# A change to a kernel

A Trainium2 kernel in Tile. Each change is traced through the code before it is run; then its result is given, and at the end why.

## The inputs

From the reference program:

~~~python
D_MODEL = 2048
BATCH = 1
SEQ = 256
DEPTH = 1
DIL_PAIRS = ((128, 1), (512, 4), (2048, 16))
N_GROUPS = len(DIL_PAIRS)
A_HEADS = 8
A_HEAD_DIM = 128
A_WIDTH = A_HEADS * A_HEAD_DIM
A_SPAN = 128
A_BLOCK = 128
G_HEADS = 4
G_DK = D_MODEL // 2
G_DV = D_MODEL
G_HK = G_DK // G_HEADS
G_HV = G_DV // G_HEADS
G_RANK = 16
G_TAU = 16.0
G_CHUNK = 64
N_BUCKETS = 32
MAX_DIST = 2048
D_FF = 5632
CONV_W = 3
LN_EPS = 1e-5
ALPHA = (2 * DEPTH) ** 0.25
BETA = (8 * DEPTH) ** -0.25
IN_SIZES = (A_WIDTH,) * (3 * N_GROUPS) + (G_DK, G_DK, G_DV, G_DV, G_RANK, D_MODEL, D_MODEL)
IN_COLS = sum(IN_SIZES)
kernel_name = 'hybrid_dilated_gla_convffn'
_drawn_inputs = setup_inputs
def setup_inputs(seed: int = 0) -> dict:
    key = jax.random.key(seed)
    ks = jax.random.split(key, 20)
    def nrm(k, shape, scale):
        return jax.random.normal(k, shape, jnp.float32) * scale
    L = DEPTH
    return {
        'x': nrm(ks[0], (BATCH, SEQ, D_MODEL), 1.0),
        'w_in': nrm(ks[1], (L, D_MODEL, IN_COLS), D_MODEL ** -0.5),
        'gla_gate_w': nrm(ks[2], (L, G_RANK, G_DK), G_RANK ** -0.5),
        'gla_gate_b': nrm(ks[3], (L, G_DK), 0.1),
        'gla_norm_g': 1.0 + nrm(ks[4], (L, G_HV), 0.02),
        'w_proj_a': nrm(ks[5], (L, A_WIDTH, D_MODEL), A_WIDTH ** -0.5),
        'w_proj_b': nrm(ks[6], (L, G_DV, D_MODEL), G_DV ** -0.5),
        'w_out': nrm(ks[7], (L, D_MODEL, D_MODEL), BETA * D_MODEL ** -0.5),
        'rel_bias': nrm(ks[8], (N_BUCKETS, N_GROUPS * A_HEADS), 0.5),
        'ln1_g': 1.0 + nrm(ks[9], (L, D_MODEL), 0.02),
        'ln1_b': nrm(ks[10], (L, D_MODEL), 0.02),
        'ffn_w_gate': nrm(ks[11], (L, D_MODEL, D_FF), D_MODEL ** -0.5),
        'ffn_w_up': nrm(ks[12], (L, D_MODEL, D_FF), D_MODEL ** -0.5),
        'ffn_conv_w': nrm(ks[13], (L, CONV_W, D_FF), CONV_W ** -0.5),
        'ffn_conv_b': nrm(ks[14], (L, D_FF), 0.02),
        'ffn_w_down': nrm(ks[15], (L, D_FF, D_MODEL), BETA * D_FF ** -0.5),
        'ln2_g': 1.0 + nrm(ks[16], (L, D_MODEL), 0.02),
        'ln2_b': nrm(ks[17], (L, D_MODEL), 0.02),
    }
def setup_inputs(seed=0):
    import zlib
    import numpy as np
    out = dict(_drawn_inputs(seed))
    spreads = {}
    factors = {'gla_gate_w': 3.372,
     'gla_gate_b': 8.0,
     'gla_norm_g': 23.999,
     'ln1_g': 2.671,
     'ln1_b': 2.724,
     'ffn_conv_b': 8.0,
     'ln2_g': 8.409,
     'ln2_b': 8.202,
     'rel_bias': 3.457}
    for name, (base, spread) in spreads.items():
        noise = np.random.default_rng([zlib.crc32(name.encode()), seed]).standard_normal(out[name].shape)
        drawn = base * np.exp(spread * noise) if base else spread * noise
        out[name] = __import__('jax').numpy.asarray(drawn.astype(out[name].dtype))
    for name, factor in factors.items():
        out[name] = (out[name] * factor).astype(out[name].dtype)
    return out
~~~

## The kernel

This version passes the check below.

~~~python
import math
from contextlib import ExitStack
import numpy as np
import concourse.bass as bass
import concourse.tile as tile
from concourse import mybir
from concourse._compat import with_exitstack
from concourse.masks import make_identity
F32 = mybir.dt.float32
F32R = mybir.dt.float32r
AF = mybir.ActivationFunctionType
ALU = mybir.AluOpType
AX = mybir.AxisListType
P = 128
S = 256
D = 2048
NH = 8
HD = 128
GH = 4
DFF = 5632
NF = DFF // P
RANK = 16
CH = 64
DILS = (1, 4, 16)
SPAN = 128
NBUCKET = 32
MAXDIST = 2048
EPS = 1e-5
ALPHA = 2.0 ** 0.25
TAU = 16.0
NEG = -1e30
FSPLIT = (20, 20, 4)
C_GQ = 9216
C_GK = C_GQ + 1024
C_GV = C_GK + 1024
C_GR = C_GV + 2048
C_GL = C_GR + 2048
C_MA = C_GL + RANK
C_MB = C_MA + D
P_GB = 0
P_NG = 8
P_L1G = 12
P_L1B = 28
P_CW = 44
P_CB = P_CW + 3 * NF
NPAR = P_CB + NF
@with_exitstack
def hybrid_layer(ctx: ExitStack, tc: tile.TileContext, wp, xt, wgl, gw, par, relb, onehot, ln2, out):
    nc = tc.nc
    cpool = ctx.enter_context(tc.tile_pool(name="cpool", bufs=1))
    wpool = ctx.enter_context(tc.tile_pool(name="wpool", bufs=2))
    bpool = ctx.enter_context(tc.tile_pool(name="bpool", bufs=1))
    tpool = ctx.enter_context(tc.tile_pool(name="tpool", bufs=2))
    psm = ctx.enter_context(tc.tile_pool(name="psm", bufs=4, space=bass.MemoryType.PSUM))
    psx = ctx.enter_context(tc.tile_pool(name="psx", bufs=4, space=bass.MemoryType.PSUM))
    dpool = ctx.enter_context(tc.tile_pool(name="dpool", bufs=1, space=bass.MemoryType.DRAM))
    ACT_LN_EXP = "natural_log_exp_and_others"
    def act_set(name, after):
        with tc.issue_after(after.ins):
            nc.scalar.preload_act_table_set(name)
    loaded = nc.scalar.preload_act_table_set(ACT_LN_EXP)
    n_blk = [0]
    def blk(name, dt=F32):
        n_blk[0] += 1
        return bpool.tile([P, 512], dt, tag="blk", name=f"{name}_{n_blk[0]}", bufs=NBLK)
    def tmp(name, dt=F32):
        n_blk[0] += 1
        return tpool.tile([P, S], dt, tag="tmp", name=f"{name}_{n_blk[0]}", bufs=NTMP)
    def big(name, shape, dt=F32):
        n_blk[0] += 1
        return tpool.tile([P, *shape], dt, tag="big", name=f"{name}_{n_blk[0]}", bufs=7)
    def few(name, n, bufs=4):
        n_blk[0] += 1
        return tpool.tile([P, n], F32, tag=name, name=f"{name}_{n_blk[0]}", bufs=bufs)
    def bank(name):
        n_blk[0] += 1
        return psx.tile([P, 512], F32, tag="psx", name=f"{name}_{n_blk[0]}")
    def mbank(name):
        n_blk[0] += 1
        return psm.tile([P, 512], F32, tag="psm", name=f"{name}_{n_blk[0]}")
    one = cpool.tile([P, 1], F32, name="one")
    nc.vector.memset(one, 1.0)
    eps = cpool.tile([P, 1], F32, name="eps")
    nc.gpsimd.memset(eps, EPS)
    n_piece = [0]
    def split(hi, lo, src, engine=nc.vector):
        nc.scalar.activation(hi, src, AF.Copy)
        engine.tensor_tensor(lo, src, hi.bitcast(F32), op=ALU.subtract)
    def piece_in_blocks(i, on_pool=None):
        ws = []
        if on_pool is not None:
            raws = wpool.tile([P, 2048], F32, tag="raw", name=f"raw_{i}", bufs=3)
            nc.sync.dma_start(raws, wp[i])
        for c in range(4):
            cols = slice(c * 512, (c + 1) * 512)
            if on_pool is None:
                raw = blk("braw")
                nc.sync.dma_start(raw, wp[i, :, cols])
            else:
                raw = raws[:, cols]
            ws.append((blk("bhi", F32R), blk("blo", F32R)))
            split(*ws[-1], raw, nc.gpsimd if c in (on_pool or ()) else nc.vector)
        return ws
    def piece(before=(None,)):
        i = n_piece[0]
        n_piece[0] += 1
        raw = wpool.tile([P, 2048], F32, tag="raw", name=f"raw_{i}", bufs=3)
        hi = wpool.tile([P, 2048], F32R, tag="whi", name=f"whi_{i}")
        lo = wpool.tile([P, 2048], F32R, tag="wlo", name=f"wlo_{i}")
        n = 2048 // len(before)
        for k, f in enumerate(before):
            if f is not None:
                f()
            c = slice(k * n, (k + 1) * n)
            nc.sync.dma_start(raw[:, c], wp[i, :, c])
            split(hi[:, c], lo[:, c], raw[:, c])
        return hi, lo
    side = []
    def pump(n=1):
        for _ in range(n):
            if side:
                side.pop(0)()
    def drain():
        while side:
            side.pop(0)()
    def xtiles(name):
        return [bpool.tile([P, 4, 512], F32R, tag="xhl", name=f"{name}_{j}", bufs=4) for j in range(4)]
    X = xtiles("x")
    def load_x(j):
        def f():
            xr = blk("xraw")
            nc.sync.dma_start(xr, xt[:, j * 512 : (j + 1) * 512])
            k = slice(2 * (j % 2), 2 * (j % 2) + 2)
            xv = xr.rearrange("p (k t) -> p k t", k=2)
            split(X[j // 2][:, k, :S], X[j // 2][:, k, S:], xv)
        return f
    def xkc(xs, kc):
        return xs[kc // 4][:, kc % 4, :]
    def b_tile(name, parts, opnd, nk):
        ps = mbank(name)
        for kc in range(nk):
            hi, lo = parts(kc)
            xo = opnd(kc)
            nc.tensor.matmul(ps, hi, xo, start=(kc == 0), stop=False)
            nc.tensor.matmul(ps[:, S:], lo, xo[:, :S], start=False, stop=(kc == nk - 1))
        return ps
    def b16(name, opnd, cuts=1):
        hi, lo = piece((None,) * cuts)
        sl = lambda kc: (hi[:, kc * P : (kc + 1) * P], lo[:, kc * P : (kc + 1) * P])
        return b_tile(name, sl, opnd, 16)
    def b16_three(names, opnd, second):
        by_cols = lambda hi, lo: lambda kc: [a[:, kc * P : (kc + 1) * P] for a in (hi, lo)]
        ws = [by_cols(*piece((None,) * 4))]
        by_blk = lambda b: lambda kc: [a[:, (kc % 4) * P : (kc % 4 + 1) * P] for a in b[kc // 4]]
        ws.append(by_blk(second))
        ws.append(by_blk(piece_in_blocks(n_piece[0] + 1, (0, 1))))
        n_piece[0] += 2
        pss = [mbank(n) for n in names]
        for kc in range(16):
            xo = opnd(kc)
            for w, ps in zip(ws, pss):
                h, l = w(kc)
                nc.tensor.matmul(ps, h, xo, start=(kc == 0), stop=False)
                nc.tensor.matmul(ps[:, S:], l, xo[:, :S], start=False, stop=(kc == 15))
        return pss
    def halves(a):
        return a.rearrange("p (a c) -> p a c", a=2)
    def evacuate(name, pss, parts=False):
        out = []
        for ps in pss:
            if parts:
                two = blk(name, F32R), blk(name, F32R)
                split(*two, ps)
                out.append(two)
            else:
                out.append(blk(name))
                nc.scalar.activation(out[-1], ps, AF.Copy)
        return out
    def b_sum(ps, dst):
        a = tmp("pa")
        nc.scalar.activation(a, ps[:, :S], AF.Copy)
        nc.vector.tensor_tensor(dst, ps[:, S:], a, op=ALU.add)
    def a_part(ps, xo, hi, lo, t, first, last):
        xh = xo[:, t * P : (t + 1) * P]
        xl = xo[:, S + t * P : S + (t + 1) * P]
        nc.tensor.matmul(ps, xh, hi, start=first, stop=False)
        nc.tensor.matmul(ps, xh, lo, start=False, stop=False)
        nc.tensor.matmul(ps, xl, hi, start=False, stop=last)
    def a_chunk(name, opnd, nk, first=None, n_pump=1):
        pss = [mbank(f"{name}_t{t}") for t in range(2)]
        for k0 in range(0, nk, 4):
            hi, lo = piece(first(k0 // 4)) if first else piece()
            for k in range(4):
                kc = k0 + k
                w = slice(k * 512, (k + 1) * 512)
                for t in range(2):
                    a_part(pss[t], opnd(kc), hi[:, w], lo[:, w], t, kc == 0, kc == nk - 1)
            pump(n_pump)
        return pss
    def a_pair_by_half(name, opnd, second):
        hi, lo = piece()
        n_piece[0] += 1
        cols = [slice(k * 512, (k + 1) * 512) for k in range(4)]
        pcs = [[(hi[:, c], lo[:, c]) for c in cols], second]
        pss = [[mbank(f"{name}_t{t}") for t in range(2)] for _ in pcs]
        for t in range(2):
            for ws, ps in zip(pcs, pss):
                for k in range(4):
                    a_part(ps[t], opnd(k), *ws[k], t, k == 0, k == 3)
        return pss
    xop = lambda kc: xkc(X, kc)
    ident = cpool.tile([P, P], F32, name="ident")
    make_identity(nc, ident)
    prm = cpool.tile([P, NPAR], F32, name="prm")
    nc.gpsimd.dma_start(prm, par)
    pc = lambda c: prm[:, c : c + 1]
    ones = cpool.tile([P, P], F32, name="ones")
    nc.gpsimd.memset(ones, 1.0)
    rmask = cpool.tile([P, 512], F32, name="rmask")
    nc.gpsimd.memset(rmask, 1.0)
    nc.gpsimd.memset(rmask.rearrange("p (c t) -> p c t", t=CH)[:, :, 0:1], 0.0)
    gbufs = []
    for i in range(3):
        g = cpool.tile([P, S + 2], F32, name=f"gbuf{i}")
        nc.gpsimd.memset(g[:, 0:2], 0.0)
        gbufs.append(g)
    bvs = dpool.tile([NH, 3, 384], F32, name="bvs")
    bvd = dpool.tile([NH, 3, 32, 384], F32, name="bvd")
    rb = cpool.tile([NBUCKET + 1, 24], F32, name="rb")
    nc.sync.dma_start(rb, relb)
    def distances(g):
        o = blk("oh")[: NBUCKET + 1, :384]
        nc.sync.dma_start(o, onehot[:, g * 384 : (g + 1) * 384])
        def f():
            pb = bank("pbias")
            nc.tensor.matmul(pb[:NH, :384], rb[:, g * NH : (g + 1) * NH], o, start=True, stop=True)
            bv = blk("bv")
            nc.vector.tensor_copy(bv[:NH, :384], pb[:NH, :384])
            nc.sync.dma_start(bvs[:, g], bv[:NH, :384])
        return f
    def copies():
        nc.sync.dma_start(bvd, bvs[:, :, None, :].to_broadcast([NH, 3, 32, 384]))
    side.extend([lambda: None] * 4 + [distances(g) for g in range(3)] + [copies])
    scale = HD ** -0.5
    YA = [None] * NH
    def attend(h, qk, vs, hp, hv):
        st = {}
        def bias():
            T = big("bias", (3, S))
            r = bvd[h]
            for q in range(0, P, 32):
                src = bass.AP(r.tensor, r.offset + 127 - q, [[383, 32], [32 * 384, 3], [1, S]])
                nc.gpsimd.dma_start(T[q : q + 32], src)
            st["T"] = T
        def scores(g):
            def f():
                if not g:
                    st["s"] = blk("s0")[:, :384], big("s1", (768,))
                q, k = (x[hp] for x in qk[g])
                for t in range(2):
                    n = (t + 1) * P
                    ps = bank("ps")
                    nc.tensor.matmul(ps[:, : 2 * n], q[:, t * P : (t + 1) * P], halves(k)[:, :, :n], start=True, stop=False)
                    nc.tensor.matmul(ps[:, n : 2 * n], q[:, S + t * P : S + (t + 1) * P], k[:, :n], start=False, stop=True)
                    s = st["s"][t][:, g * n : (g + 1) * n]
                    for part, rest in ((ps[:, n : 2 * n], st["T"][:, g, S - n :]), (ps[:, :n], s)):
                        nc.vector.scalar_tensor_tensor(s, part, scale, rest, op0=ALU.mult, op1=ALU.add)
            return f
        def soft(t):
            def f():
                s = st["s"][t]
                nm = few("nm", 1)
                nc.vector.tensor_reduce(nm, s, axis=AX.X, op=ALU.max, negate=True)
                l = few("l", 1)
                nc.scalar.activation(s, s, AF.Exp, bias=nm, accum_out=l)
                rl = few("rl", 1)
                nc.vector.reciprocal(rl, l)
                nc.vector.tensor_scalar_mul(s, s, rl)
            return f
        def turn(g):
            def f():
                pt = bank("ppt")
                s0, s1 = st["s"]
                nc.tensor.transpose(pt[:, 0:P], s0[:, g * P : (g + 1) * P], ident)
                for kt in range(2):
                    c = g * S + kt * P
                    nc.tensor.transpose(pt[:, (kt + 1) * P : (kt + 2) * P], s1[:, c : c + P], ident)
                p = big("pT", (2, 384), F32R)
                split(p[:, 0], p[:, 1], pt[:, :384])
                st["p", g] = p
            return f
        def mix(g):
            def f():
                if not g:
                    st["po"] = bank("po")
                po, p = st["po"], st["p", g]
                v0, v1 = ([a[:, hv * P : (hv + 1) * P] for a in vs[g][t]] for t in range(2))
                nc.tensor.matmul(po, v0[0], p[:, :, :S], start=(g == 0), stop=False)
                nc.tensor.matmul(po[:, S:], v0[1], p[:, 0, :S], start=False, stop=False)
                nc.tensor.matmul(halves(po)[:, :, P:], v1[0], p[:, :, S:], start=False, stop=False)
                nc.tensor.matmul(po[:, S + P :], v1[1], p[:, 0, S:], start=False, stop=(g == 2))
                if g == 2:
                    f32 = tmp("yaf")
                    b_sum(po, f32)
                    y = blk("ya", F32R)
                    split(y[:, :S], y[:, S:], f32)
                    YA[h] = y
            return f
        return bias, [scores(g) for g in range(3)], [soft(0), soft(1), turn(0), turn(1), mix(0), turn(2), mix(1), mix(2)]
    def both(a, b):
        for x, y in zip(a, b):
            side.extend([x, y])
    for half in range(2):
        vs = []
        for g in range(3):
            starts = None
            if half == 0 and g == 0:
                starts = lambda j: [load_x(2 * j), None, load_x(2 * j + 1), None]
            with tc.issue_after(loaded.ins):
                pss = a_chunk("v", xop, 16, starts, n_pump=1 + half)
            vs.append(evacuate("v", pss, parts=True))
        for pr in range(2):
            qk = []
            st = [attend(4 * half + 2 * pr + j, qk, vs, j, 2 * pr + j) for j in range(2)]
            for g in range(3):
                two = []
                for which in range(2):
                    hl = []
                    for j in range(2):
                        ps = b16("qk", xop)
                        f = tmp("qkf")
                        b_sum(ps, f)
                        hl.append(blk("qk", F32R))
                        split(hl[j][:, :S], hl[j][:, S:], f)
                        pump()
                    two.append(hl)
                qk.append(two)
                if not g:
                    both(st[0][:1], st[1][:1])
                both(st[0][1][g : g + 1], st[1][1][g : g + 1])
            both(st[0][2], st[1][2])
    GK, GQ, GV = [], [], []
    for dst in (GK, GQ):
        for h in range(GH):
            b = blk("gqk")
            for j in range(2):
                ps = b16("gqk", xop)
                b_sum(ps, b[:, j * S : (j + 1) * S])
                pump(2)
            dst.append(b)
    drain()
    glr = tmp("glr")
    nc.gpsimd.dma_start(glr, wgl)
    glh = tmp("glh", F32R)
    gll = tmp("gll", F32R)
    split(glh, gll, glr)
    places = [slice(r, r + RANK) for r in (0, 32, 64)]
    stack = slice(0, 64 + RANK)
    gws = []
    for j in range(2):
        w = blk("gws")
        nc.gpsimd.memset(w[stack], 0.0)
        for r in places:
            nc.gpsimd.dma_start(w[r], gw[:, j * 512 : (j + 1) * 512])
        gws.append(blk("gwp", F32R))
        nc.scalar.activation(gws[j][stack], w[stack], AF.Copy)
        r = places[1]
        nc.vector.tensor_tensor(gws[j][r], w[r], gws[j][r].bitcast(F32), op=ALU.subtract)
    gl = tmp("gl")
    nc.gpsimd.memset(gl[stack], 0.0)
    pg = bank("pgl")
    for kc in range(16):
        w = slice(kc * RANK, (kc + 1) * RANK)
        xo = xop(kc)
        nc.tensor.matmul(pg[:RANK], glh[:, w], xo, start=(kc == 0), stop=False)
        nc.tensor.matmul(pg[:RANK, S:], gll[:, w], xo[:, :S], start=False, stop=(kc == 15))
    nc.scalar.activation(gl[:RANK], pg[:RANK, :S], AF.Copy)
    nc.vector.tensor_tensor(gl[:RANK], pg[:RANK, S:], gl[:RANK], op=ALU.add)
    for r in places[1:]:
        nc.sync.dma_start(gl[r], gl[:RANK])
    glp = tmp("glp", F32R)
    nc.scalar.activation(glp[stack], gl[stack], AF.Copy)
    r = places[2]
    nc.vector.tensor_tensor(glp[r], gl[r], glp[r].bitcast(F32), op=ALU.subtract)
    O = [None] * 8
    def gla(h):
        st = {}
        def gate():
            pz = bank("pz")
            z = blk("gz")
            for j in range(2):
                dt = 2 * h + j
                c = slice(j * S, (j + 1) * S)
                nc.tensor.matmul(pz[:, c], gws[h // 2][stack, (dt % 4) * P : (dt % 4 + 1) * P], glp[stack], start=True, stop=True)
                nc.scalar.activation(z[:, c], pz[:, c], AF.Identity, bias=pc(P_GB + dt))
            a = blk("ga")
            nc.scalar.activation(a, z, AF.Abs)
            nc.scalar.activation(a, a, AF.Exp, scale=-1.0)
            nc.scalar.activation(a, a, AF.Ln, bias=one)
            nc.vector.scalar_tensor_tensor(z, z, 0.0, a, op0=ALU.min, op1=ALU.subtract)
            c = blk("gc")
            nc.vector.tensor_tensor_scan(c, rmask, z, 0.0, op0=ALU.mult, op1=ALU.add)
            st["c"] = c
        def decay():
            c = st["c"]
            e1 = blk("ge1")
            nc.scalar.activation(e1, c, AF.Exp, scale=1.0 / TAU)
            e2 = blk("ga")
            nc.scalar.activation(e2, c, AF.Exp, scale=-1.0 / TAU)
            c4 = c.rearrange("p (n t) -> p n t", t=CH)
            d = blk("gz")
            d4 = d.rearrange("p (n t) -> p n t", t=CH)
            last = c4[:, :, CH - 1 : CH].to_broadcast([P, 8, CH])
            nc.vector.tensor_tensor(d4, last, c4, op=ALU.subtract)
            nc.scalar.activation(d, d, AF.Exp, scale=1.0 / TAU)
            st["e1"], st["e2"], st["e3"] = e1, e2, d
        def keys():
            q, k = GQ[h], GK[h]
            e1, e2, e3 = st["e1"], st["e2"], st["e3"]
            nc.vector.scalar_tensor_tensor(q, q, 256.0 ** -0.5, e1, op0=ALU.mult, op1=ALU.mult)
            xk = [big("xk", (2, 3, 2, CH)) for _ in range(2)]
            grp = lambda g: xk[g // 3][:, :, g % 3]
            v = lambda a: a.rearrange("p (j n t) -> p j n t", j=2, t=CH)
            k4, i4, n4, e14 = v(k), v(e2), v(e3), v(e1)
            tt = lambda o, a, b: nc.vector.tensor_tensor(o, a, b, op=ALU.mult)
            tt(grp(0), k4[:, :, 0:2], i4[:, :, 0:2])
            tt(grp(3), k4[:, :, 2:4], i4[:, :, 2:4])
            nc.scalar.activation(grp(1)[:, :, 1], grp(0)[:, :, 1], AF.Copy)
            nc.scalar.activation(grp(4)[:, :, 1], grp(3)[:, :, 1], AF.Copy)
            tt(grp(1)[:, :, 0], k4[:, :, 0], n4[:, :, 0])
            tt(grp(2)[:, :, 1], k4[:, :, 1], n4[:, :, 1])
            tt(grp(4)[:, :, 0], k4[:, :, 2], n4[:, :, 2])
            l1 = e14[:, :, 1, CH - 1 : CH].to_broadcast([P, 2, CH])
            l2 = e14[:, :, 2, CH - 1 : CH].to_broadcast([P, 2, CH])
            tt(grp(2)[:, :, 0], grp(1)[:, :, 0], l1)
            qx = tmp("qx")
            q4, qx4 = v(q), qx.rearrange("p (j n t) -> p j n t", j=2, t=CH)
            nc.scalar.activation(qx4[:, :, 0], q4[:, :, 2], AF.Copy)
            tt(qx4[:, :, 1], q4[:, :, 3], l2)
            st["qx"] = qx
            st["xk"] = xk
        def att():
            xk, q, qx = st["xk"], GQ[h], st["qx"]
            pa = bank("patt")
            for grp, c, n, col in ((0, 0, 1, 0), (1, 1, 1, 64), (2, 2, 2, 128), (3, 2, 1, 256), (4, 3, 1, 320)):
                for j in range(2):
                    x = qx[:, j * P : (j + 1) * P] if n == 2 else q[:, j * S + c * CH : j * S + (c + 1) * CH]
                    nc.tensor.matmul(
                        pa[:, col : col + n * CH],
                        xk[grp // 3][:, j, grp % 3].rearrange("p a t -> p (a t)"),
                        x, start=(j == 0), stop=(j == 1),
                    )
            a = blk("att")
            nc.scalar.activation(a[:, :384], pa[:, :384], AF.Copy)
            av = a.rearrange("p (b c) -> p b c", b=2)[:, :, :P]
            nc.gpsimd.affine_select(
                av, av, [[0, 2], [1, P]], ALU.is_ge, 0.0, base=0, channel_multiplier=-1
            )
            st["a"] = a
        def outs():
            a = st["a"]
            pos, sqs = [], []
            for pr in range(2):
                po = bank("pgo")
                for j in range(2):
                    e = slice((2 * pr + j) * P, (2 * pr + j + 1) * P)
                    nc.tensor.matmul(po[:, j * S : (j + 1) * S], GV[h][0][:, e], a[:, :S], start=True, stop=False)
                    nc.tensor.matmul(po[:, j * S + P : (j + 1) * S], GV[h][1][:, e], a[:, S:384], start=False, stop=True)
                sq = blk("sq")
                nc.scalar.activation(sq, po, AF.Square)
                pos.append(po)
                sqs.append(sq)
            nc.vector.tensor_tensor(sqs[0], sqs[0], sqs[1], op=ALU.add)
            ss = tmp("pa")
            nc.vector.tensor_tensor(ss, sqs[0][:, :S], sqs[0][:, S:], op=ALU.add)
            pn = bank("pn")
            nc.tensor.matmul(pn[:, :S], ones, ss, start=True, stop=True)
            rs = tmp("rs")
            nc.scalar.activation(rs, pn[:, :S], AF.Ln, scale=1.0 / 512, bias=eps)
            nc.scalar.activation(rs, rs, AF.Exp, scale=-0.5)
            rb2 = rs[:, None, :].to_broadcast([P, 2, S])
            for pr in range(2):
                o = blk("o")
                nc.vector.tensor_tensor(
                    o.rearrange("p (j t) -> p j t", j=2), pos[pr].rearrange("p (j t) -> p j t", j=2), rb2, op=ALU.mult
                )
                O[2 * h + pr] = o
        return [gate, decay, keys, att], outs
    for h in range(GH):
        stages, o = gla(h)
        side.extend(stages)
        GV.append(evacuate("gv", a_chunk("gv", xop, 16, n_pump=2)))
        side.append(o)
    drain()
    YP = []
    yop = lambda kc: YA[kc]
    for i in range(8):
        hi, lo = piece()
        b = blk("yp")
        for j in range(2):
            sl = lambda kc, j=j: (
                hi[:, kc * S + j * P : kc * S + (j + 1) * P],
                lo[:, kc * S + j * P : kc * S + (j + 1) * P],
            )
            ps = b_tile("yp", sl, yop, 8)
            b_sum(ps, b[:, j * S : (j + 1) * S])
        YP.append(b)
    OB = []
    for e in range(16):
        ps = b16("gr", xop)
        g = tmp("gr")
        b_sum(ps, g)
        sg = tmp("sg")
        nc.scalar.activation(sg, g, AF.Sigmoid)
        nc.vector.scalar_tensor_tensor(sg, sg, pc(P_NG + e % 4), g, op0=ALU.mult, op1=ALU.mult)
        j = slice((e % 2) * S, (e % 2 + 1) * S)
        nc.vector.tensor_tensor(sg, sg, O[e // 2][:, j], op=ALU.mult)
        o = blk("ob", F32R)
        split(o[:, :S], o[:, S:], sg)
        OB.append(o)
    YH = []
    oop = lambda kc: OB[kc]
    for d in range(16):
        j = slice((d % 2) * S, (d % 2 + 1) * S)
        y = tmp("y")
        for br in range(2):
            ps = b16("m", xop)
            m = tmp("gr")
            b_sum(ps, m)
            sg = tmp("sg")
            gated = nc.scalar.activation(sg, m, AF.Sigmoid)
            if br == 0:
                nc.vector.tensor_tensor(y, sg, YP[d // 2][:, j], op=ALU.mult)
            else:
                pb = b16("pb", oop)
                yb = tmp("yb")
                b_sum(pb, yb)
                nc.vector.tensor_tensor(yb, yb, sg, op=ALU.mult)
                nc.vector.tensor_tensor(y, y, yb, op=ALU.add)
        o = blk("yh", F32R)
        split(o[:, :S], o[:, S:], y)
        YH.append(o)
    act_set(ACT_LN_EXP, gated)
    R = []
    s1 = blk("s12")
    cen = tmp("cen")
    hop = lambda kc: YH[kc]
    r_of = lambda d: R[d // 2][:, (d % 2) * S : (d % 2 + 1) * S]
    def residual(d):
        if d % 2 == 0:
            R.append(blk("r"))
        xo = xop(d)
        r = r_of(d)
        nc.gpsimd.tensor_tensor(r, xo[:, :S].bitcast(F32), xo[:, S:].bitcast(F32), op=ALU.add)
        if d:
            nc.vector.scalar_tensor_tensor(r, r, ALPHA, cen, op0=ALU.mult, op1=ALU.subtract)
    for d in range(16):
        if d == 8:
            up0 = piece_in_blocks(n_piece[0] + 9)
        if d == 0:
            residual(0)
        r = r_of(d)
        ps = b16("wo", hop, 4 if d == 15 else 1)
        if d == 0:
            nc.vector.scalar_tensor_tensor(r, r, ALPHA, ps[:, :S], op0=ALU.mult, op1=ALU.add)
            nc.vector.tensor_tensor(r, r, ps[:, S:], op=ALU.add)
            pm = bank("pcen")
            nc.tensor.matmul(pm[:, :S], ones, r, start=True, stop=True)
            nc.scalar.activation(cen, pm[:, :S], AF.Copy, scale=1.0 / P)
            nc.vector.tensor_tensor(r, r, cen, op=ALU.subtract)
            nc.vector.tensor_copy(s1[:, :S], r)
            nc.scalar.activation(s1[:, S:], r, AF.Square)
            residual(1)
            residual(2)
            continue
        if d < 14:
            residual(d + 2)
        nc.vector.tensor_tensor(r, r, ps[:, :S], op=ALU.add)
        nc.vector.tensor_tensor(r, r, ps[:, S:], op=ALU.add)
        sq = tmp("sg")
        nc.scalar.activation(sq, r, AF.Square)
        if d < 15:
            nc.gpsimd.tensor_tensor(s1[:, :S], s1[:, :S], r, op=ALU.add)
            nc.gpsimd.tensor_tensor(s1[:, S:], s1[:, S:], sq, op=ALU.add)
    pn = [bank("pln") for _ in range(2)]
    for p, c in zip(pn, (0, S)):
        nc.tensor.matmul(p[:, :S], ones, s1[:, c : c + S], start=True, stop=False)
    nc.tensor.matmul(pn[0][:, :S], ones, r, start=False, stop=True)
    summed = nc.tensor.matmul(pn[1][:, :S], ones, sq, start=False, stop=True)
    m2 = tmp("m2")
    nc.scalar.activation(m2, pn[0][:, :S], AF.Square, scale=1.0 / D)
    mu = tmp("mu")
    nc.scalar.activation(mu, pn[0][:, :S], AF.Copy, scale=1.0 / D)
    nc.vector.scalar_tensor_tensor(m2, pn[1][:, :S], 1.0 / D, m2, op0=ALU.mult, op1=ALU.subtract)
    nc.scalar.activation(m2, m2, AF.Ln, bias=eps)
    nc.scalar.activation(m2, m2, AF.Exp, scale=-0.5)
    keep = bank("keep")
    with tc.issue_after(summed.ins):
        for _ in range(4):
            nc.tensor.matmul(keep, ones, s1, start=True, stop=True)
    X1 = xtiles("x1")
    for d in range(16):
        (nc.vector if d < 4 else nc.gpsimd).tensor_tensor(r_of(d), r_of(d), mu, op=ALU.subtract)
    for d in range(16):
        r, hi, lo = r_of(d), X1[d // 4][:, d % 4, :S], X1[d // 4][:, d % 4, S:]
        b = pc(P_L1B + d)
        nc.vector.scalar_tensor_tensor(r, r, pc(P_L1G + d), m2, op0=ALU.mult, op1=ALU.mult)
        main = nc.scalar.activation(hi, r, AF.Identity, bias=b)
        if d == 11:
            held = main
        nc.vector.scalar_tensor_tensor(lo, r, b, hi.bitcast(F32), op0=ALU.add, op1=ALU.subtract)
    for d in range(16):
        nc.scalar.activation(r_of(d), r_of(d), AF.Identity, bias=pc(P_L1B + d))
    ACC = [[blk("acc") for _ in range(4)] for _ in range(2)]
    def back(n, t):
        def f():
            pt = bank("pback")
            for j in range(4):
                d = 4 * n + j
                src = R[d // 2][:, (d % 2) * S + t * P : (d % 2) * S + (t + 1) * P]
                nc.tensor.transpose(pt[:, j * P : (j + 1) * P], src, ident)
            nc.scalar.activation(ACC[t][n], pt, AF.Copy, scale=ALPHA)
        return f
    side.extend(back(n, t) for n in range(4) for t in range(2))
    G2, B2 = [], []
    f0 = 0
    x1op = lambda kc: xkc(X1, kc)
    stats = [tpool.tile([P, 4, 6], F32, tag=f"st{t}", name=f"st{t}", bufs=1) for t in range(2)]
    for part, nf in enumerate(FSPLIT):
        last = part == len(FSPLIT) - 1
        H = []
        if last:
            for which, dst in ((0, G2), (1, B2)):
                for n in range(4):
                    b = blk("ln2")
                    src = ln2[which : which + 1, n * 512 : (n + 1) * 512].to_broadcast([P, 512])
                    nc.gpsimd.dma_start(b, src)
                    dst.append(b)
            last_piece = piece_in_blocks(n_piece[0] + 2 * nf + 3)
        for f in range(f0, f0 + nf):
            if f == 0:
                early = dict(zip("gun", b16_three(("fg", "fu", "fg"), x1op, up0)))
            ps = early["g"] if f == 0 else early["n"] if f == 1 else b16("fg", x1op)
            g = gbufs[f % 3]
            b_sum(ps, g[:, 2:])
            c = tmp("gr")
            w = lambda i: pc(P_CW + i * NF + f)
            nc.scalar.activation(c, g[:, 0:S], AF.Identity, scale=w(0), bias=pc(P_CB + f))
            nc.vector.scalar_tensor_tensor(c, g[:, 1 : S + 1], w(1), c, op0=ALU.mult, op1=ALU.add)
            nc.vector.scalar_tensor_tensor(c, g[:, 2 : S + 2], w(2), c, op0=ALU.mult, op1=ALU.add)
            sg = tmp("sg")
            gated = nc.scalar.activation(sg, c, AF.Silu)
            if f == 1:
                with tc.issue_after(held.ins):
                    ps = b16("fu", x1op, 1)
            else:
                ps = early["u"] if f == 0 else b16("fu", x1op)
            u = tmp("yb")
            b_sum(ps, u)
            nc.vector.tensor_tensor(u, u, sg, op=ALU.mult)
            hb = blk("h", F32R)
            split(hb[:, :S], hb[:, S:], u)
            H.append(hb)
            pump()
        drain()
        hk = lambda kc: H[kc]
        for n in range(0, 4, 2):
            if last and n == 2:
                two = a_pair_by_half("wd", hk, last_piece)
            else:
                two = [a_chunk("wd", hk, nf) for _ in range(2)]
            for t in range(2):
                for i in range(2):
                    a = ACC[t][n + i]
                    nc.vector.tensor_tensor(a, a, two[i][t], op=ALU.add)
                    if last:
                        nc.vector.bn_stats(stats[t][:, n + i, :], a)
        f0 += nf
    act_set(ACT_LN_EXP, gated)
    norm = []
    for t in range(2):
        mv = few("mv", 2, 2)
        nc.vector.bn_aggr(mv, stats[t].rearrange("p a b -> p (a b)"))
        rs = few("rs1", 1, 2)
        nc.scalar.activation(rs, mv[:, 1:2], AF.Ln, bias=eps)
        nc.scalar.activation(rs, rs, AF.Exp, scale=-0.5)
        ms = few("ms", 1, 2)
        nc.vector.scalar_tensor_tensor(ms, mv[:, 0:1], -1.0, rs, op0=ALU.mult, op1=ALU.mult)
        norm.append((mv[:, 0:1], rs, ms))
    for t in range(2):
        mean, rs, ms = norm[t]
        for n in range(4):
            a = ACC[t][n]
            o = out[t * P : (t + 1) * P, n * 512 : (n + 1) * 512]
            if n == 0:
                nc.scalar.activation(a, a, AF.Identity, scale=rs, bias=ms)
                nc.gpsimd.tensor_tensor(a, a, G2[n], op=ALU.mult)
                nc.gpsimd.tensor_tensor(a, a, B2[n], op=ALU.add)
            else:
                nc.vector.scalar_tensor_tensor(a, a, mean, G2[n], op0=ALU.subtract, op1=ALU.mult)
                nc.vector.scalar_tensor_tensor(a, a, rs, B2[n], op0=ALU.mult, op1=ALU.add)
            (nc.scalar if (t, n) == (1, 0) else nc.sync).dma_start(o, a)
NBLK = 38
NTMP = 14
def _by_rows(w, c, n):
    k = w.shape[0] // P
    return w[:, c : c + n].reshape(k, P, n).transpose(1, 0, 2).reshape(P, k * n)
def _pieces(w_in, w_proj_a, w_proj_b, w_out, gate, up, down):
    out = []
    b = lambda w, c: out.append(_by_rows(w, c, P))
    def a(w, c):
        for k in range(0, w.shape[0], 512):
            out.append(_by_rows(w[k : k + 512], c, 512))
    for half in range(2):
        for g in range(3):
            a(w_in, g * 3072 + 2048 + half * 512)
        for pr in range(2):
            for g in range(3):
                for which in range(2):
                    for j in range(2):
                        b(w_in, g * 3072 + which * 1024 + (4 * half + 2 * pr + j) * P)
    for c in (C_GK, C_GQ):
        for i in range(8):
            b(w_in, c + i * P)
    for h in range(GH):
        a(w_in, C_GV + h * 512)
    for i in range(8):
        out.append(_by_rows(w_proj_a, i * S, S))
    for i in range(16):
        b(w_in, C_GR + i * P)
    for d in range(16):
        b(w_in, C_MA + d * P)
        b(w_in, C_MB + d * P)
        b(w_proj_b, d * P)
    for d in range(16):
        b(w_out, d * P)
    f0 = 0
    for nf in FSPLIT:
        for f in range(f0, f0 + nf):
            b(gate, f * P)
            b(up, f * P)
        for n in range(4):
            a(down[f0 * P : (f0 + nf) * P], n * 512)
        f0 += nf
    return np.stack(out)
def _bucket_rows():
    out = np.zeros((NBUCKET + 1, 3, 384), np.float32)
    dist = np.arange(SPAN + 1, dtype=np.int64)
    half = NBUCKET // 2
    for g, dil in enumerate(DILS):
        d = dil * dist
        big = half + (
            np.log(np.maximum(d, 1).astype(np.float32) / np.float32(half))
            / np.float32(math.log(MAXDIST / half)) * np.float32(NBUCKET - half)
        ).astype(np.int32)
        bucket = np.where(d < half, d, np.minimum(big, NBUCKET - 1))
        out[NBUCKET, g] = NEG
        for off in range(SPAN + 1):
            j = 255 - dil * off
            if j >= 0:
                out[bucket[off], g, j] = 1.0
                out[NBUCKET, g, j] = 0.0
    return out.reshape(NBUCKET + 1, 3 * 384)
def _columns(v):
    return v.reshape(-1, P).T
def _layout(i):
    f = lambda k: np.asarray(i[k])
    w_in = f("w_in")[0]
    cw = f("ffn_conv_w")[0]
    par = np.concatenate(
        [_columns(f("gla_gate_b")[0]), _columns(f("gla_norm_g")[0]), _columns(f("ln1_g")[0]), _columns(f("ln1_b")[0])]
        + [_columns(cw[k]) for k in range(3)] + [_columns(f("ffn_conv_b")[0])],
        axis=1,
    )
    return {
        "wp": _pieces(
            w_in, f("w_proj_a")[0], f("w_proj_b")[0], f("w_out")[0],
            f("ffn_w_gate")[0], f("ffn_w_up")[0], f("ffn_w_down")[0],
        ),
        "xt": f("x")[0].T.reshape(16, P, S).transpose(1, 0, 2).reshape(P, 16 * S),
        "wgl": _by_rows(w_in, C_GL, RANK),
        "gw": f("gla_gate_w")[0],
        "par": par,
        "relb": np.concatenate([f("rel_bias"), np.ones((1, 24), np.float32)]),
        "onehot": _bucket_rows(),
        "ln2": np.stack([f("ln2_g")[0], f("ln2_b")[0]]),
    }
def kernel(**inputs):
    import concourse.bacc as bacc
    from concourse.bass_utils import run_bass_kernel_spmd
    nc = bacc.Bacc("TRN2", target_bir_lowering=False, num_devices=1)
    arrays, args = {}, []
    for name, a in _layout(inputs).items():
        a = np.ascontiguousarray(a)
        arrays[f"in_{name}"] = a
        args.append(nc.dram_tensor(f"in_{name}", a.shape, mybir.dt.from_np(a.dtype), kind="ExternalInput").ap())
    out = nc.dram_tensor("out_0", (S, D), F32, kind="ExternalOutput").ap()
    with tile.TileContext(nc) as tc:
        hybrid_layer(tc, *args, out)
    r = run_bass_kernel_spmd(nc, [arrays], core_ids=[0])
    return np.asarray(r.results[0]["out_0"]).reshape(1, S, D)
~~~

## The check

Each version is built for the chip and then run in the instruction-level simulator with its race detector on. The run must end, and the outputs must be finite and agree with the reference within bounds. A version can fail by a data race, a semaphore race, a deadlock, NaN or inf, wrong values, a read of memory that it has not written, or a refusal by the build. The simulator fills memory that was never written with NaN and refuses most reads of bytes that still belong to an earlier tile. Tile gives a tile its slot at its first write; tiles of one tag take their slots in the order in which the code first writes them, while other ready work may be reordered; a deadlock over slots is found when the kernel is built. The race detector takes semaphore waits and drains, with what follows from them, as order. Queue order serves between TensorE's matmuls and transposes, except in the row-tile case below; on another engine it does not order a compute instruction's write after an earlier compute instruction's read, whatever the distance. It also counts as data races, when nothing orders them, two engines on one PSUM bank and 32-partition quadrant, reads included; two matmuls from different row tiles of one tiling mode into one bank and quadrant; and two Pool instructions in which different Q7 cores both read or both write the same 16 partitions, the cores being counted from each operand's start partition. A wait on an engine's compute instruction covers its earlier compute instructions. Most reads of SBUF or PSUM bytes last written under another tensor's name are refused, padding included.

## Change 1, to the kernel above

~~~diff
--- before.py
+++ after.py
@@ -68,7 +68,7 @@
         return tpool.tile([P, S], dt, tag="tmp", name=f"{name}_{n_blk[0]}", bufs=NTMP)
     def big(name, shape, dt=F32):
         n_blk[0] += 1
-        return tpool.tile([P, *shape], dt, tag="big", name=f"{name}_{n_blk[0]}", bufs=7)
+        return tpool.tile([P, *shape], dt, tag="big", name=f"{name}_{n_blk[0]}", bufs=5)
     def few(name, n, bufs=4):
         n_blk[0] += 1
         return tpool.tile([P, n], F32, tag=name, name=f"{name}_{n_blk[0]}", bufs=bufs)
@@ -89,7 +89,7 @@
     def piece_in_blocks(i, on_pool=None):
         ws = []
         if on_pool is not None:
-            raws = wpool.tile([P, 2048], F32, tag="raw", name=f"raw_{i}", bufs=3)
+            raws = wpool.tile([P, 2048], F32, tag="raw", name=f"raw_{i}", bufs=4)
             nc.sync.dma_start(raws, wp[i])
         for c in range(4):
             cols = slice(c * 512, (c + 1) * 512)
@@ -104,9 +104,15 @@
     def piece(before=(None,)):
         i = n_piece[0]
         n_piece[0] += 1
-        raw = wpool.tile([P, 2048], F32, tag="raw", name=f"raw_{i}", bufs=3)
-        hi = wpool.tile([P, 2048], F32R, tag="whi", name=f"whi_{i}")
-        lo = wpool.tile([P, 2048], F32R, tag="wlo", name=f"wlo_{i}")
+        raw = wpool.tile([P, 2048], F32, tag="raw", name=f"raw_{i}", bufs=4)
+        hi = wpool.tile([P, 2048], F32R, tag="whi", name=f"whi_{i}", bufs=3)
+        lo = wpool.tile([P, 2048], F32R, tag="wlo", name=f"wlo_{i}", bufs=3)
+        if len(before) == 1 and i % 2 == 0:
+            nc.sync.dma_start(raw, wp[i])
+            nc.scalar.activation(hi, raw, AF.Copy)
+            nc.scalar.activation(lo, hi.bitcast(F32), AF.Copy, scale=-1.0)
+            nc.gpsimd.dma_start(lo.bitcast(F32), raw if i % 4 else wp[i], accum_op=ALU.add)
+            return hi, lo
         n = 2048 // len(before)
         for k, f in enumerate(before):
             if f is not None:
@@ -163,18 +169,11 @@
                 nc.tensor.matmul(ps, h, xo, start=(kc == 0), stop=False)
                 nc.tensor.matmul(ps[:, S:], l, xo[:, :S], start=False, stop=(kc == 15))
         return pss
-    def halves(a):
-        return a.rearrange("p (a c) -> p a c", a=2)
-    def evacuate(name, pss, parts=False):
+    def evacuate(name, pss):
         out = []
         for ps in pss:
-            if parts:
-                two = blk(name, F32R), blk(name, F32R)
-                split(*two, ps)
-                out.append(two)
-            else:
-                out.append(blk(name))
-                nc.scalar.activation(out[-1], ps, AF.Copy)
+            out.append(blk(name))
+            nc.scalar.activation(out[-1], ps, AF.Copy)
         return out
     def b_sum(ps, dst):
         a = tmp("pa")
@@ -256,15 +255,14 @@
             def f():
                 if not g:
                     st["s"] = blk("s0")[:, :384], big("s1", (768,))
-                q, k = (x[hp] for x in qk[g])
+                q, k = qk[g][hp][:, :S], qk[g][hp][:, S:]
+                ps = bank("ps")
                 for t in range(2):
                     n = (t + 1) * P
-                    ps = bank("ps")
-                    nc.tensor.matmul(ps[:, : 2 * n], q[:, t * P : (t + 1) * P], halves(k)[:, :, :n], start=True, stop=False)
-                    nc.tensor.matmul(ps[:, n : 2 * n], q[:, S + t * P : S + (t + 1) * P], k[:, :n], start=False, stop=True)
+                    pt = ps[:, t * P : t * P + n]
+                    nc.tensor.matmul(pt, q[:, t * P : (t + 1) * P], k[:, :n], start=True, stop=True)
                     s = st["s"][t][:, g * n : (g + 1) * n]
-                    for part, rest in ((ps[:, n : 2 * n], st["T"][:, g, S - n :]), (ps[:, :n], s)):
-                        nc.vector.scalar_tensor_tensor(s, part, scale, rest, op0=ALU.mult, op1=ALU.add)
+                    nc.vector.scalar_tensor_tensor(s, pt, scale, st["T"][:, g, S - n :], op0=ALU.mult, op1=ALU.add)
             return f
         def soft(t):
             def f():
@@ -285,25 +283,21 @@
                 for kt in range(2):
                     c = g * S + kt * P
                     nc.tensor.transpose(pt[:, (kt + 1) * P : (kt + 2) * P], s1[:, c : c + P], ident)
-                p = big("pT", (2, 384), F32R)
-                split(p[:, 0], p[:, 1], pt[:, :384])
+                p = blk("pT")[:, :384]
+                nc.scalar.activation(p, pt[:, :384], AF.Copy)
                 st["p", g] = p
             return f
         def mix(g):
             def f():
                 if not g:
-                    st["po"] = bank("po")
+                    st["po"] = bank("po")[:, :S]
                 po, p = st["po"], st["p", g]
-                v0, v1 = ([a[:, hv * P : (hv + 1) * P] for a in vs[g][t]] for t in range(2))
-                nc.tensor.matmul(po, v0[0], p[:, :, :S], start=(g == 0), stop=False)
-                nc.tensor.matmul(po[:, S:], v0[1], p[:, 0, :S], start=False, stop=False)
-                nc.tensor.matmul(halves(po)[:, :, P:], v1[0], p[:, :, S:], start=False, stop=False)
-                nc.tensor.matmul(po[:, S + P :], v1[1], p[:, 0, S:], start=False, stop=(g == 2))
+                v0, v1 = (vs[g][t][:, hv * P : (hv + 1) * P] for t in range(2))
+                nc.tensor.matmul(po, v0, p[:, :S], start=(g == 0), stop=False)
+                nc.tensor.matmul(po[:, P:], v1, p[:, S:], start=False, stop=(g == 2))
                 if g == 2:
-                    f32 = tmp("yaf")
-                    b_sum(po, f32)
                     y = blk("ya", F32R)
-                    split(y[:, :S], y[:, S:], f32)
+                    split(y[:, :S], y[:, S:], po)
                     YA[h] = y
             return f
         return bias, [scores(g) for g in range(3)], [soft(0), soft(1), turn(0), turn(1), mix(0), turn(2), mix(1), mix(2)]
@@ -318,22 +312,17 @@
                 starts = lambda j: [load_x(2 * j), None, load_x(2 * j + 1), None]
             with tc.issue_after(loaded.ins):
                 pss = a_chunk("v", xop, 16, starts, n_pump=1 + half)
-            vs.append(evacuate("v", pss, parts=True))
+            vs.append(evacuate("v", pss))
         for pr in range(2):
             qk = []
             st = [attend(4 * half + 2 * pr + j, qk, vs, j, 2 * pr + j) for j in range(2)]
             for g in range(3):
-                two = []
+                two = [blk("qk") for _ in range(2)]
                 for which in range(2):
-                    hl = []
                     for j in range(2):
                         ps = b16("qk", xop)
-                        f = tmp("qkf")
-                        b_sum(ps, f)
-                        hl.append(blk("qk", F32R))
-                        split(hl[j][:, :S], hl[j][:, S:], f)
+                        b_sum(ps, two[j][:, which * S : (which + 1) * S])
                         pump()
-                    two.append(hl)
                 qk.append(two)
                 if not g:
                     both(st[0][:1], st[1][:1])
@@ -700,7 +689,7 @@
                 nc.vector.scalar_tensor_tensor(a, a, mean, G2[n], op0=ALU.subtract, op1=ALU.mult)
                 nc.vector.scalar_tensor_tensor(a, a, rs, B2[n], op0=ALU.mult, op1=ALU.add)
             (nc.scalar if (t, n) == (1, 0) else nc.sync).dma_start(o, a)
-NBLK = 38
+NBLK = 28
 NTMP = 14
 def _by_rows(w, c, n):
     k = w.shape[0] // P
~~~

### Trace

1. The hunks in order.
- `big`: tag "big" goes from 7 to 5 slots of 3072 bytes.
- `piece_in_blocks`: tag "raw" goes from 3 to 4 slots of 8 KiB.
- `piece`: raw has 4 slots, whi and wlo 3 each. For even `i` with one cut, lo comes from a negated ACT copy plus an accumulating GpSimd DMA.
- `halves` is removed; `evacuate` gives one F32 blk per bank.
- `scores`: both `t` share one bank, with F32 q and k in single matmuls.
- `turn`: p moves from "big" to one F32 blk of 384 columns.
- `mix`: two F32 matmuls into a 256-column `po`, then a split straight from PSUM.
- Main loop: `vs` is 6 blks per half, qk 2 blks per `g`.
- `NBLK` goes from 38 to 28.

2. Space in KiB per partition. Removed: 10 blks × 2 = 20, and 2 big × 3 = 6. Added: raw 8, whi 8, wlo 8. Net is −2, so growth is no concern.

3. The new lo path. `nc.scalar.activation(lo, hi.bitcast(F32), AF.Copy, scale=-1.0)` writes −hi, then `nc.gpsimd.dma_start(lo.bitcast(F32), raw if i % 4 else wp[i], accum_op=ALU.add)` adds raw. Is it legal? The Trainium skill (DMA: Bandwidth & Descriptors) gives accumulation during DMA to GpSimd only, and casting too; both sides here are F32 and the issuer is GpSimd. The same page warns that nothing holds the bytes between the accumulate's read and write. The only earlier writer of lo is the ACT copy, a tracked write-after-write dependency; the matmul reads come later and are tracked. raw was filled by the sync DMA before hi reads it; for `i % 4 == 0` the source is the input in DRAM, which nothing writes. The result raw − hi is the same residual as before. Whether the builder objects to an F32R matmul operand whose last writer is an F32 DMA view is not shown by any printed line; a small doubt stays.

4. `scores`: `pt = ps[:, t * P : t * P + n]`. t=0 covers columns 0:128, t=1 columns 128:384, so they are disjoint. Does the second `start=True` spoil the first group? It clears bits only and the first group has already stopped, so its data stays. The PE write of t=1 against the Vector read of t=0 is in the same bank; Tile serializes same-bank pairs of two engines. q is `[:, :S]` and k `[:, S:]`, written by `which*S`: which=0 is q, which=1 is k. This closes.

5. `mix`: g=0 `start=True` over 256 columns sets the bits; `po[:, P:]` with v1 and `p[:, S:]` (columns 256:384) is 128 wide and accumulates. p layout is 0:128 from s0, then 128:384 from s1; key block 0 for both query blocks is columns 0:256, key block 1 is 256:384. It matches v0 and v1. The split reads one PSUM operand per instruction. It closes.

6. "big" with 5 slots: two T and two s1 live for a pair, with the next pair's T arriving after. In half 0, the pr 1 biases are queued behind the pr 0 mixes, so by then s1 is released: at most 4. GLA uses two xk per head, consumed in `att` before the next head's `keys`. Five is enough.

7. "blk" with 28 slots, attention. After half 1, pr 1: YA 4, vs 6, qk 6, s0 2, pT 2 = 20. During GK head 0, `turn(2)` adds 2 and one gqk adds 1: 23. During GQ head 2: YA 6, vs 6, s0 2, pT 4, gqk 7 = 25. Both fit.

8. GLA: YA 8, gqk 8, gwp 2, plus decay's c, e1, e2, d: 22. Later heads free GK and GQ while O grows, e.g. head 3: YA 8, gqk 2, gwp 1, O 6, plus 4 = 21. The YP loop ends at YA 8 + O 8 + YP 8 = 24. It fits.

9. The OB loop: at e=14, YP 8, O 1, OB 15 = 24. At e=15, O[7] is still read by the multiply before the split; counting it until released gives 1 + 8 + 16 = 25. It fits.

10. The YH loop, code unchanged: `pb = b16("pb", oop)` with `oop = lambda kc: OB[kc]` reads all 16 OB tiles for every d, so all 16 stay live until d=15. `o = blk("yh", F32R)` adds one per d, kept by `hop` for the wo loop. YP[d//2] is read at br 0 and leaves after odd d.
- d=0: 16 + 8 + 1 = 25.
- d=1: YP 7, YH 2: 25.
- d=7: YP[4..7] is 4, YH 8: 28, exactly full.
- d=8: YP[4] is still needed by d=9, so 4; OB 16; YH 9: 29 against 28.
Can anything free a slot? YP[4] is released by d=9's `tensor_tensor(y, sg, YP[4])`. That could run early if reordering is allowed: `y` is a tmp and its operands do not need YH[8]. So the count at d=8 is not by itself conclusive.

11. Following that correction: suppose all YP reads run ahead. Then OB 16 + YH 12 = 28, and YH[12] needs a slot. OB is released only by the d=15 `pb`. Could that run ahead too? For each d, y (tag "tmp", 14 slots) stays live until the split into YH[d], and that split for d=12 is the one blocked. Piece tiles are recycled freely, so PE work alone could advance; but first writes of tmp follow code order. For d=8 to 15, eight y tiles plus transient m, a, sg, yb would be needed. The blocked split is itself ahead in code order: reaching d=15's pb needs `yh` splits of 8..14 overtaken by 7 iterations of PE, ACT and Vector work. Is that forbidden? No printed line forbids it in principle, since the splits for 8..14 are merely waiting for slots, with 8 y tiles of 14 held.

12. The wo loop settles it regardless. YH 16 is live up to d=15 of `b16("wo", hop...)`. At d=8, `up0 = piece_in_blocks(n_piece[0] + 9)` writes 8 blks (4 bhi, 4 blo), read only by `b16_three` in the FFN, after X1 exists, which needs every r. R[0..4] (5, or more with look-ahead) and s1 (1) are also live: 16 + 5 + 1 + 8 = 30, above 28. These eight come first in blk order, before R[5], since `residual(10)` is emitted at d=8 after up0. R[5], R[6] and R[7] must be first-written after up0. wo d=15 needs R[7], but its matmuls alone need only YH and psum banks: four mbanks, and banks of d=10 on are drained only by adds into R[5]. So PE can reach at most about four wo tiles past d=9, not d=15. YH therefore cannot be freed: 16 + 8 + R 5 + s1 1 = 30 required, 28 owned. No reordering breaks this cycle.

13. Weighing. Attention, the accumulating DMA and the new PSUM layouts hold up in the lines shown. The slot cycle over "blk" is certain on every order, at the latest in the wo loop, and is found while building. The residual doubt is a builder rule on the F32R operand. The forecast is a deadlock over slots.

Verdict before the run: it deadlocks (chance of passing: 4 in 100).

### Result

The version deadlocked.

~~~text
DeadlockException: Deadlock detected!
Tile blo_831_8958 (needed by I-8960, InstTensorTensor from kernel.py::88) is waiting for a slot of tag 'blk' of pool 'bpool' (bufs=28); all of that tag's slots are held by bhi_824_8945, bhi_827_8951, bhi_830_8957, blo_825_8946, blo_828_8952, braw_829_8955, r_802_8553, r_805_8605, r_809_8695, r_814_8791, r_819_8887, s12_800_8551, yh_604_6425, yh_617_6566, yh_630_6708, yh_643_6849, yh_656_6991, yh_669_7132, yh_682_7274, yh_695_7415, yh_708_7557, yh_721_7698, yh_734_7840, yh_747_7981, yh_760_8123, yh_773_8264, yh_786_8406, yh_799_8547.
Tile wo_850_9262 (needed by I-9263, InstMatmult from kernel.py::150) is waiting for a slot of tag 'psm' of pool 'psm' (bufs=4); all of that tag's slots are held by wo_840_9070, wo_843_9118, wo_845_9166, wo_848_9214.
Tile raw_198_9784 (needed by I-9787, InstDMACopy from kernel.py::111) is waiting for a slot of tag 'raw' of pool 'wpool' (bufs=4); all of that tag's slots are held by raw_194_9480, raw_195_9629, raw_196_9682, raw_197_9731.
If the tiles on a line above must be live at the same time, raise bufs= for their tag or give some of them another tag.
  line 787, in kernel: with tile.TileContext(nc) as tc:
~~~

## Trying a fix

Step 12 found it: `blo_831` waits for "blk" while 16 `yh`, five `r`, `s12` and six tiles of `up0` hold all 28. The repair must put R[5] to R[7] ahead of `up0`; emission at `d == 13` does so without more space.

~~~diff
--- before.py
+++ after.py
@@ -545,6 +545,6 @@
             nc.vector.scalar_tensor_tensor(r, r, ALPHA, cen, op0=ALU.mult, op1=ALU.subtract)
     for d in range(16):
-        if d == 8:
-            up0 = piece_in_blocks(n_piece[0] + 9)
+        if d == 13:
+            up0 = piece_in_blocks(n_piece[0] + 4)
         if d == 0:
             residual(0)
~~~

By `d == 13` all eight R tiles are emitted, so 16 + 8 + 1 = 25 slots are held; `up0` starts in three and gets the rest when `wo` 15 frees YH. Its index still names the first up piece. `b16_three` peaks at 25, and FFN at 28 both for 20 H plus ACC and in the last part. The open risk is hidden behind the deadlock: the builder or simulator may refuse the F32R `lo` written by an F32 accumulating DMA. Chance of passing: 66 in 100.

The patched version was refused by the build.

~~~text
DOES NOT COMPILE: [INTERNAL_ERROR] [NCC_INLA001] Unhandled exception with message: === BIR verification failed ===
Reason: Instruction output is consumed by FP32r matmult I-316 but is not rounded to FP32r
Instruction: I-314
Opcode: DMACopy
Instruction Source: (DMACopy: I-314)Source Kernel "kernel:"File "kernel.py",line 114
Output index: 0
Argument AP:
Access Pattern: [[2048,128],[1,2048]]
Offset: 0
Memory Location: {wlo_4_310}@SB<0,97536>(128x8192)#Internal DebugInfo: <wlo_4_310||[128, 2048]>
[cut]
~~~

### A second try, on top of the first

The build now refuses the F32R operand; no slot deadlock is reported, so the first fault is gone and the doubt of step 3 shows. DMACopy I-314, line 114, writes all 2048 columns of `wlo_4_310`, which FP32r matmult I-316 consumes without rounding. In `piece`, `lo` is first rounded as minus hi, but `accum_op=ALU.add` then rewrites it through `lo.bitcast(F32)`, so its last writer stores plain F32. Every even one-cut piece does so; the message is cut after its first instruction. The repair must make an engine write F32R after the sum. Rounding `lo` in place would leave a DMA among its writers; so minus hi is accumulated into `raw`, which no matmul reads, and ACT copies the sum to `lo`. The `wp[i]` source goes, since `raw` already holds those values.

~~~diff
--- before.py
+++ after.py
@@ -112,5 +112,6 @@
             nc.scalar.activation(hi, raw, AF.Copy)
             nc.scalar.activation(lo, hi.bitcast(F32), AF.Copy, scale=-1.0)
-            nc.gpsimd.dma_start(lo.bitcast(F32), raw if i % 4 else wp[i], accum_op=ALU.add)
+            nc.gpsimd.dma_start(raw, lo.bitcast(F32), accum_op=ALU.add)
+            nc.scalar.activation(lo, raw, AF.Copy)
             return hi, lo
         n = 2048 // len(before)
~~~

Both writers of `lo` are now ACT instructions with F32R output, and `raw` gets raw minus hi, the same residual as `split`. Tile tracks the dependences: the DMA follows both ACT reads and writes, and the last copy follows the DMA. No tile or byte is added. Risks left are the accumulating DMA itself in the simulator, another refusal behind the cut, and the unrun F32 attention path, whose indices hold in steps 4 and 5. Chance of passing: 80 in 100.

The patched version passed the check.

The run confirms both patches together; the version was not run on a chip. They cure both faults, and `raw` minus hi still comes from the accumulating DMA. Given up are the earlier `up0` loads, the `wp[i]` source and the direct sum in `lo`. "The repair must put R[5] to R[7]" is false: by the count, 33 slots would also do. Their 10 KiB would come from the fourth `raw` (8 KiB) and the 2 KiB that step 2 finds spare; that was not run. "must make an engine write F32R" overstates: the message asks for rounding.

## Why change 1 failed

Tiles of one tag are first written in code order, so a tile that would free a slot cannot pass an earlier first write that waits; this comes from the check's text. Before the change 38 slots covered the 33 that these lines keep live. The second rule comes from the build's message: DMACopy I-314, which here writes an operand of FP32r matmult I-316, must round it. Before, `split` wrote every weight `lo` through a Vector or Pool instruction with F32R output.

On a chip. The build stops while the instructions are being ordered, so no program exists and nothing reaches a chip.

The trace in hindsight. Step 12 decided the first fault, and its persistent sum of 30 holds.
False in step 12: "writes 8 blks (4 bhi, 4 blo)"; it writes 12, with 4 braw, and the 29th request already blocks. Also "drained only by adds into R[5]": d = 12 and 13 go to R[6]. Also "5, or more with look-ahead": R[5] is first written after `up0`, so there are never more than the five that the result lists.
False in step 11: "with 8 y tiles of 14 held"; if YH[12] blocks first, only d = 12 to 15 wait, 4 y tiles.
The first result settles the doubt of steps 10 and 11: all 16 yh tiles were written with 28 slots. The patched version keeps 28 and passes, although the code-order count climbs past step 10's 29 to 32 at d = 14 (OB 16, YP 1, YH 15), so later reads do run ahead.
Step 3's F32R doubt was a real second fault, hidden by the deadlock. Its "the same residual as before" leaves out the rounding that the old `lo` had, and step 13's "the accumulating DMA" does not hold up as written.

To carry over. When a change lowers the slot count of a shared tag, sum the live tiles at every later phase that uses the tag, including prefetched blocks such as `up0` and the raw tile each one needs, and check whether the tiles that would free a slot must themselves be written later. When it gives an F32R operand a new writer, check that this writer rounds too.
